# A change to a kernel

A Trainium2 kernel in raw Bass. Each change is traced through the code before it is run; then its result is given, and at the end why.

## The inputs

From the reference program:

~~~python
D_MODEL = 1024
BATCH = 1
SEQ = 256
DEPTH = 4
CHUNK = 64
N_MIXERS = 3
EPS = 1e-6
N_FOX = (DEPTH + 2) // 3
N_S5 = (DEPTH + 1) // 3
N_POOL = DEPTH // 3
FOX_HEADS = 16
FOX_HEAD_DIM = D_MODEL // FOX_HEADS
Q_BLOCK = 128
FOX_IN = 3 * D_MODEL + FOX_HEADS
FORGET_BIAS_CENTER = 3.0
S5_GROUP = 16
S5_GROUPS = D_MODEL // S5_GROUP
S5_STATE = 64
S5_DT_MIN = 1e-3
S5_DT_MAX = 1e-1
POOL_WINDOWS = (2, 4, 8, 16)
POOL_GROUPS = len(POOL_WINDOWS)
POOL_WIDTH = D_MODEL // POOL_GROUPS
D_FF = -(-8 * D_MODEL // (3 * 256)) * 256
F32 = jnp.float32
DEPTH_2 = 2
ROPE_BASE = 10000.0
LN_EPS = 1e-5
NEG = -1e30
RET_HEADS = 4
RET_DIM = 64
RET_W = RET_HEADS * RET_DIM
MLA_HEADS = 8
MLA_NOPE = 64
MLA_ROPE = 32
MLA_V = 64
MLA_Q_RANK = 256
MLA_KV_RANK = 128
MLA_W = MLA_HEADS * MLA_V
MLSTM_HEADS = 4
MLSTM_DIM = 64
MLSTM_W = MLSTM_HEADS * MLSTM_DIM
MLSTM_CONV = 4
MIX_W = RET_W + MLA_W + MLSTM_W
D_IN = sum(IN_SIZES)
D_FF_2 = 2816
N_EXPERTS = 8
TOP_K = 2
D_FF_EXPERT = 3584
def setup_inputs(seed=0):
    out = dict(first_inputs(seed))
    for name, value in second_inputs(seed + 1).items():
        if name != "x":
            out[name + "_2"] = value
    return out
def setup_inputs(seed=0):
    import zlib
    import numpy as np
    out = dict(_drawn_inputs(seed))
    spreads = {}
    factors = {'s5_a_re': 62.792,
     'pool_b': 7.781,
     'ret_gn_w_2': 28.514,
     'mla_q_norm_w_2': 8.0,
     'mla_kv_norm_w_2': 8.0,
     'mlstm_conv_b_2': 8.0,
     'mlstm_b_i_2': 8.0,
     'mlstm_gn_w_2': 8.0,
     'ln1_w_2': 3.332,
     'ln1_b_2': 3.355,
     'ln2_w_2': 3.801,
     'ln2_b_2': 3.406}
    for name, (base, spread) in spreads.items():
        noise = np.random.default_rng([zlib.crc32(name.encode()), seed]).standard_normal(out[name].shape)
        drawn = base * np.exp(spread * noise) if base else spread * noise
        out[name] = jnp.asarray(drawn.astype(out[name].dtype))
    for name, factor in factors.items():
        out[name] = (out[name] * factor).astype(out[name].dtype)
    return out
~~~

## The kernel

This version passes the check below. Parts that the changes do not touch are left out, as marked.

~~~python
from contextlib import ExitStack
import numpy as np
import concourse.bass as bass
from concourse import mybir
P = 128
S = 256
TT = S // P
D = 1024
KD = D // P
DEPTH1 = 4
N_HEADS = 16
HD = 64
D_FF = 2816
# ... lines 14 to 25 left out
NEG = -1e30
RING = 3
PROB_X = 23552
SLOT = 6144
FC = 256
NSUB = FC // P
CAP = 88
EW = 896
ET = EW // P
ET_A = 4
# ... lines 36 to 41 stand in the diff
ALU = mybir.AluOpType
ACT = mybir.ActivationFunctionType
F32 = mybir.dt.float32
BF16 = mybir.dt.bfloat16
# ... lines 46 to 49 left out
def constant_table():
# ... lines 51 to 56 left out
    chunk = np.where(q < (k // 64 + 1) * 64, 0.0, NEG)
    late["mla_mask"] = np.concatenate([chunk, np.zeros((P, P)), chunk], 1)
    up = np.where(q >= k, 0.0, NEG)
# ... lines 60 to 107 left out
    at, out, n = {}, [], 0
    for part in (early, late):
# ... lines 110 to 132 left out
        self.count = {}
# ... lines 134 to 140 left out
    def up(self, name, n=1):
        self.count[name] = self.count.get(name, 0) + n
        return self.value(name)
# ... lines 144 to 146 left out
        reg, adds, before, rounds = self.loops.pop()
# ... lines 148 to 159 left out
def build(nc, inp, table, out):
# ... lines 161 to 163 left out
    with ctx:
        def sb(name, shape, dt=F32):
            return ctx.enter_context(nc.sbuf_tensor(name, shape, dt))
        def sem(name):
            return ctx.enter_context(nc.semaphore(name))
        ring = sb("ring", [P, RING, SLOT])
# ... lines 170 to 177 left out
        arena = sb("arena", [P, ARENA])
# ... lines 179 to 181 left out
        r_diag = sb("norm_scale_diagonal", [P, TT, P])
        r_cols = sb("norm_scale_columns", [P, S])
        heads_b = sb("heads_b", [P, 16])
        ps = ctx.enter_context(nc.psum_tensor("ps", [P, 8, 512], F32))
        def cst(name, p=P, lo=0, n=None):
            a, width = const_at[name]
            if a >= n_early:
                a += LATE_AT - n_early
                return arena[0:p, a + lo:a + (width if n is None else lo + n)]
            return const[0:p, a + lo:a + (width if n is None else lo + n)]
        ident = cst("ident")
        eps1, eps2, one = (small[:, 240 + i:241 + i] for i in range(3))
# ... lines 194 to 217 left out
        v_rows = cv(TT, D)
# ... lines 219 to 221 left out
        cv = Carve()
        cv(TT, D)
        silu = cv(2, NSUB * S)
        hid = cv(2, NSUB * S)
# ... lines 226 to 237 stand in the diff
        v_g = cv(8, GPT, CK, C5)
        k_all = cv(8, CK, C5)
        uT = cv(8, S)
        b_zip = cv(C5 + G5 * 2 * C5)
        cv.at = 25616
        s5p = cv(12, G5)
        a_re, a_im, dt5, mag, phi_hi, phi_lo, k_re, k_im, t0, t1, t2, t3 = (s5p[:, i, :] for i in range(12))
# ... lines 245 to 273 left out
        rowv = arena[:, 15360:17408].rearrange("p (a n) -> p a n", a=2)
# ... lines 275 to 321 left out
        loaded = [sem(f"slot_loaded{i}") for i in range(RING)]
        released = [sem(f"slot_released{i}") for i in range(RING)]
# ... lines 324 to 328 left out
        x_part = sem("x_quarters_ready")
        z_ready = sem("normalised_rows_ready")
        norm_loaded = sem("norm_vectors_loaded")
        gate_scaled = sem("gate_scaled")
        t_ready = sem("weight_sums_ready")
# ... lines 334 to 340 stand in the diff
        full_dve = sem("psum_full_for_dve")
        drained_act = sem("act_drained_psum")
        drained_dve = sem("dve_drained_psum")
        act_to_dve = sem("act_result_for_dve")
        dve_to_act = sem("dve_result_for_act")
        dve_to_pe = sem("dve_result_for_pe")
        act_step = sem("act_step_done")
        dve_step = sem("dve_step_done")
        gate_full = sem("gate_full")
        up_full = sem("up_full")
        silu_ready = sem("silu_ready")
        hid_ready = sem("hidden_ready")
# ... lines 353 to 369 left out
        rows_loaded = sem("row_vectors_loaded")
# ... lines 371 to 378 left out
        MAGIC = 1.5 * 2.0 ** 23
        PI = 3.1415925
        TWO_PI_HI, TWO_PI_LO = 6.28125, 2 * np.pi - 6.28125
        block = ctx.enter_context(nc.Block())
# ... lines 383 to 390 stand in the diff
            use = [0]
            sp.dma_start(x[:, :, :], inp["x"][0].rearrange("(t p) d -> p t d", p=P)).then_inc(x_loaded, 16)
            sp.dma_start(const[:, :], table[:, 0:n_early]).then_inc(const_loaded, 16)
            def slot_free():
                slot = use[0] % RING
                use[0] += 1
                if use[0] > RING:
                    sp.wait_ge(released[slot], t.up(f"released{slot}"))
                return slot
            def piece(w, c0, n, kt=KD):
                slot = slot_free()
                dst = ring[:, slot, 0:kt * n].rearrange("p (k n) -> p k n", n=n)
                src = w.rearrange("(k p) n -> p k n", p=P)[:, :, c0:c0 + n]
                cuts = [0, (kt + 2) // 3, (2 * kt + 2) // 3, kt] if kt > 2 else None
                if cuts:
                    for a, b in zip(cuts, cuts[1:]):
                        sp.dma_start(dst[:, a:b], src[:, a:b]).then_inc(loaded[slot], 16)
                else:
                    third = n // 4
                    for a, b in ((0, third), (third, 2 * third), (2 * third, n)):
                        sp.dma_start(dst[:, :, a:b], src[:, :, a:b]).then_inc(loaded[slot], 16)
            def chunk(gate, up, down, f0):
                slot = slot_free()
                for i, w in enumerate((gate, up)):
                    sp.dma_start(ring[:, slot, i * 2048:(i + 1) * 2048].rearrange("p (k n) -> p k n", n=FC),
                                 w.rearrange("(k p) n -> p k n", p=P)[:, :, bass.ds(f0, FC)]).then_inc(loaded[slot], 16)
                sp.dma_start(ring[:, slot, 4096:6144].rearrange("p (s n) -> p s n", n=D),
                             down[bass.ds(f0, FC), :].rearrange("(s p) n -> p s n", p=P)).then_inc(loaded[slot], 16)
            def ffn(key):
# ... lines 420 to 425 stand in the diff
                piece(w, 2048, 512)
                for c0 in (0, D, 512, D + 512):
                    piece(w, c0, 512)
                for c0 in (0, 512):
                    piece(inp["fox_w_out"][j], c0, 512)
            def s5():
                piece(inp["s5_w_in"][0], 0, 512)
                piece(inp["s5_w_in"][0], 512, 512)
                sp.wait_ge(taps_done, 1)
                for c0 in (0, D, 512, D + 512):
                    piece(inp["s5_w_glu"][0], c0, 512)
            def pool():
                piece(inp["pool_w"][0].rearrange("g c d -> (g c) d"), 0, S)
# ... lines 439 to 449 stand in the diff
                    piece(w, c0, n)
                piece(inp["mla_w_uq_2"][l], 0, 768, kt=2)
                piece(inp["mla_w_ukv_2"][l], 0, D, kt=1)
# ... lines 453 to 459 stand in the diff
                    for slot in PIECE_SLOTS[j]:
                        sp.wait_ge(released[slot], t.count[f"released{slot}"] + 1)
                else:
                    sp.wait_ge(z_ready, 4 * TT)
            def expert_stretch(gate, up, down, f0, first):
                def place(j):
                    if first:
                        place_free(j)
                    else:
                        sp.wait_ge(ex_released[j], t.up(f"ex_released{j}"))
# ... lines 470 to 479 left out
                sp.dma_start(pieces[5][:, 0:2 * D].rearrange("p (s n) -> p s n", n=D),
                             down[bass.ds(f0 + ET_A * P, 2 * P), :].rearrange("(p s) n -> p s n", s=2)).then_inc(ex_loaded[5], 16)
                sp.dma_start(pieces[5][:, 2 * D:3 * D], down[bass.ds(f0 + (ET - 1) * P, P), :]).then_inc(ex_loaded[5], 16)
            def moe_pass(b):
                for e in range(N_EXP):
                    gate, up, down = (inp[k][0, e] for k in ("moe_w_gate_2", "moe_w_up_2", "moe_w_down_2"))
                    done = 0
                    if b == e == 0:
                        expert_stretch(gate, up, down, 0, True)
                        done = 1
# ... lines 490 to 494 left out
            sp.wait_ge(overflow_ready, 1)
# ... lines 496 to 499 left out
            sp.wait_ge(out_ready, 1)
# ... lines 501 to 503 left out
        def _(act):
# ... lines 505 to 525 left out
            def then(ins):
                ins.then_inc(act_step, 1)
                act.wait_ge(act_step, t.up("act_step"))
            def drain(ins):
                ins.then_inc(drained_act, 1)
                return t.up("drained_act")
            def full():
                act.wait_ge(full_act, t.up("full_act"))
# ... lines 534 to 548 left out
            def ffn(beside=None, fast=True):
                for c in range(N_CH):
                    par = t.count.get("gate_full", 0) % 2
                    t.up("gate_full")
                    act.wait_ge(gate_scaled, t.up("gate_scaled"))
                    g = gu[:, par, 0, :] if fast else silu[:, par, :]
                    act.activation(g, g, ACT.Silu).then_inc(silu_ready, 1)
                    if beside:
                        beside(c)
# ... lines 558 to 688 left out
            def turned_z(base, w, b, l):
                for j in (0, 2):
# ... lines 691 to 695 left out
                    last = drain(ins)
                return last
            def hybrid(l):
# ... lines 699 to 766 left out
                for c in range(4):
                    name, dst = ("ret_gn_w_2", c) if c < 2 else ("mlstm_gn_w_2", 4 + c)
# ... lines 769 to 866 left out
        def _(pe):
            t = Tally()
            use = [0]
            holder = {}
            def take():
                slot = use[0] % RING
                use[0] += 1
                pe.wait_ge(loaded[slot], t.up(f"loaded{slot}", 48))
                return slot
            def claim(*banks):
                for b in banks:
                    if b in holder:
                        pe.wait_ge(*holder.pop(b))
            def to_act(ins, *banks):
                ins.then_inc(full_act, 1)
                tk = (drained_act, t.up("drained_act"))
# ... lines 883 to 885 left out
            def to_dve(ins, *banks):
                ins.then_inc(full_dve, 1)
                tk = (drained_dve, t.up("drained_dve"))
                for b in banks:
                    holder[b] = tk
                return tk
            done_with = []
            def release(slot):
                done_with.append(slot)
            def carry(ins):
                if done_with:
                    ins.then_inc(released[done_with.pop()], 1)
                return ins
            def to_x(ins, part, bank):
                ins.then_inc(full_dve, 1)
                holder[bank] = (x_part, 4 * t.count["ver"] - 7 + part)
# ... lines 902 to 938 left out
            def xT_ready(tks):
                for tk in tks[2:]:
                    pe.wait_ge(*tk)
# ... lines 942 to 954 left out
            def scale_cols(b):
                pe.wait_ge(dve_to_pe, t.up("dve_to_pe"))
                claim(b)
                return to_dve(pe.matmul(ps[:, b, 0:S], lhsT=cst("ones"), rhs=r_diag[:, :, :].rearrange("p i n -> p (i n)"),
                                        start=True, stop=True), b)
            def turn_z(base):
                tks = []
                for i in range(TT):
                    pe.wait_ge(z_ready, t.up("z_ready"))
                    for j in range(4):
                        claim(base + j)
                        for kk in range(2):
                            k = 2 * j + kk
                            ins = pe.transpose(ps[:, base + j, (kk * TT + i) * P:(kk * TT + i + 1) * P],
                                               x[:, i, k * P:(k + 1) * P], ident)
                            if k == i == 0:
                                carry(ins)
# ... lines 972 to 978 stand in the diff
                h_par = h_of(t.count["hid_ready"] % 2)
                w = ring[:, slot, 4096:6144].rearrange("p (s n) -> p s n", n=D)
                def one(s, i, h):
                    return pe.matmul(ps[:, 4 + 2 * i + h, :], lhsT=h_par[:, s * S + i * P:s * S + (i + 1) * P],
                                     rhs=w[:, s, h * 512:(h + 1) * 512], start=(c == s == 0),
                                     stop=(c == N_CH - 1 and s == NSUB - 1), skip_group_check=True)
                if c < N_CH - 1:
                    for s in range(NSUB):
                        for i in range(TT):
                            for h in range(2):
                                ins = one(s, i, h)
                    ins.then_inc(released[slot], 1)
                    return
                t.up("ver")
                for h in range(2):
# ... lines 994 to 1003 stand in the diff
                slots = []
                for c in range(N_CH + 1):
                    if c < N_CH:
                        if c >= 4:
                            pe.wait_ge(turned_kept, c - 3)
                        par = (t.up("chunk") - 1) % 2
                        slot = take()
                        slots.append(slot)
                        claim(2 * par, 2 * par + 1)
                        for half, full in ((0, gate_full), (1, up_full)):
                            w = ring[:, slot, half * 2048:(half + 1) * 2048].rearrange("p (k n) -> p k n", n=FC)
                            for s in range(NSUB):
                                ins = feats(ps[:, 2 * par + half, s * S:(s + 1) * S], w, s * P, P, xT,
                                            waits=waits if c == half == s == 0 else ())
                            ins.then_inc(full, 1)
                        if c == 0:
                            scale_cols(4)
                    if c >= 1:
                        pe.wait_ge(hid_ready, t.count["hid_ready"] + 1)
# ... lines 1023 to 1081 stand in the diff
                    slot, w = wslot(512)
                    for i in range(TT):
                        b = 2 * c + i
                        claim(b)
                        to_x(rows(ps[:, b, :], mixT, i, w, 0, 512, waits=waits if b == 0 else ()), b, b)
                    release(slot)
            def fox(j):
# ... lines 1089 to 1091 left out
                to_dve(feats(ps[0:16, 7, 0:S], w, 512, 16, xT, waits=[(0, waits[1]), (4, waits[3])]), 7)
# ... lines 1093 to 1195 left out
            def s5():
                waits = raw_xT((0, 1, 2, 3))
                for c in range(2):
                    slot, w = wslot(512)
                    for m in range(4):
# ... lines 1201 to 1207 left out
                        if m % 2 == 1:
                            tk = to_dve(ins, b)
# ... lines 1210 to 1213 left out
                for j in range(GPT):
# ... lines 1215 to 1222 left out
                    if j % 2:
                        tk = (to_act, to_dve)[j // 2 % 2](ins, j // 2)
# ... lines 1225 to 1293 left out
            def pool():
# ... lines 1295 to 1298 left out
                for j in range(4):
                    claim(j)
                    mix = cst(f"pool{WINDOWS[j]}")
                    for kk in range(2):
                        k = 2 * j + kk
                        o = ps[:, j, kk * S:(kk + 1) * S]
                        ins = pe.matmul(o, lhsT=xn[:, 0, k * P:(k + 1) * P], rhs=mix[:, 0:S], start=True, stop=False,
                                        skip_group_check=True)
# ... lines 1307 to 1325 left out
            def attend(pairs, scores, v_of, ahead=None, behind=None, bank=lambda h: 6 + h % 2, of_pair=None):
                pt = {}
                for i in range(pairs + 3):
# ... lines 1329 to 1344 left out
                    if i >= 3:
# ... lines 1346 to 1356 left out
                        old_tk, tk = (tk if h else None), to_dve(ins, b)
# ... lines 1358 to 1378 left out
            def hybrid(l, waits):
# ... lines 1380 to 1532 left out
                slots = [wslot(512) for _ in range(2)]
# ... lines 1534 to 1564 left out
            def moe_pass(nth):
# ... lines 1566 to 1590 left out
                def sweep(j, kh, b0, frees, full):
# ... lines 1592 to 1594 left out
                    for f in range(ET):
                        w_f = w_pairs[:, :, f // 2, f % 2] if f < ET - 1 else w[:, :, f * P:(f + 1) * P]
                        bank, c0 = b0 + f // ET_A, f % ET_A * CAP
# ... lines 1598 to 1605 left out
                def down(j, s0, n, frees):
                    pe.wait_ge(ex_loaded[j], t.up(f"ex_loaded{j}", EX_LOADS[j]))
                    pe.wait_ge(hid_ready, t.up("hid_ready"))
                    w = pieces[j].rearrange("p (s n) -> p s n", n=D)
                    for m in range(KD):
                        o = ps[:, 4 + m // 4, (m % 4) * CAP:(m % 4 + 1) * CAP]
                        for s in range(n):
                            for h in HALVES:
                                ins = pe.matmul(o[h], lhsT=w[:, s, m * P + h.start:m * P + h.stop],
                                                rhs=hid_e[:, (s0 + s) * CAP:(s0 + s + 1) * CAP], start=False, stop=False,
                                                skip_group_check=True)
                                if m == s == h.start == 0:
                                    ins.then_inc(ex_released[frees], 1)
                    return ins
# ... lines 1620 to 1633 left out
                with pe.Fori(0, N_EXP) as e:
# ... lines 1635 to 1640 left out
                    for b in (4, 5):
                        pe.matmul(ps[:, b, :], lhsT=zeros[0:1, 0:P], rhs=zeros[0:1, :], start=True, stop=False,
                                  skip_group_check=True)
# ... lines 1644 to 1688 left out
            pe.matmul(pos, lhsT=cst("before"), rhs=sel.rearrange("p i e -> p (i e)"), start=True, stop=False,
                      skip_group_check=True)
# ... lines 1691 to 1699 left out
        def _(dve):
            t = Tally()
            def then(ins):
                ins.then_inc(dve_step, 1)
                dve.wait_ge(dve_step, t.up("dve_step"))
# ... lines 1705 to 1707 left out
            def signal(which, n=1):
                signal_op().then_inc(which, n)
            def drain(ins):
                ins.then_inc(drained_dve, 1)
                return t.up("drained_dve")
            def full():
                dve.wait_ge(full_dve, t.up("full_dve"))
            def raw_xT(g, banks, sums=True):
                for j, b in enumerate(banks):
# ... lines 1717 to 1721 left out
                    if sums and j == 1:
                        dve.wait_ge(drained_dve, t.value("drained_dve"))
                        token_sums(early=True)
                if sums:
                    dve.wait_ge(drained_dve, t.value("drained_dve"))
                    token_sums(early=False)
            def token_sums(early):
                (a11, a12), (a21, a22) = xA
                tt = dve.tensor_tensor
                if early:
                    tt(S3, a11, a21, ALU.subtract).then_inc(s_ready, 1)
                    t.up("s_ready")
                    return
                for o, a, b, op in ((S1, a21, a22, ALU.add), (S2, S1, a11, ALU.subtract), (S4, a12, S2, ALU.subtract)):
                    tt(o, a, b, op).then_inc(s_ready, 1)
                    dve.wait_ge(s_ready, t.up("s_ready"))
            def weight_sums(c, nth):
                use = FAST_USE[nth] + c
                slot, par = use % RING, (N_CH * (nth + 1) + c) % 2
                dve.wait_ge(loaded[slot], 48 * (use // RING + 1))
                (b11, b12), (b21, b22) = blocks(slot)
                t3, t2, t4 = (t_sum[:, par, i] for i in range(3))
                tt = dve.tensor_tensor
                then(tt(t3, b22, b12, ALU.subtract))
                then(tt(b12, b12, b11, ALU.subtract))
# ... lines 1747 to 1752 stand in the diff
                for i in range(TT):
                    ins = dve.tensor_scalar(r_diag[:, i, :], ident, small[:, 6 + i:7 + i], None, ALU.mult)
                ins.then_inc(dve_to_pe, 1)
            def scale_cols(b):
                full()
                dve.wait_ge(drained_dve, drain(dve.tensor_copy(r_cols[:, :], ps[:, b, 0:S])))
# ... lines 1759 to 1769 left out
            def add_x(o, src, alpha):
                if alpha is None:
                    return dve.tensor_tensor(o, o, src, ALU.add)
                return dve.scalar_tensor_tensor(out=o, in0=o, scalar=alpha, in1=src, op0=ALU.mult, op1=ALU.add)
# ... lines 1774 to 1776 left out
            def add_down(alpha):
                for h in range(2):
                    for i in range(TT):
                        full()
                        ins = add_x(x[:, i, h * 512:(h + 1) * 512], ps[:, 4 + 2 * i + h, :], alpha)
                        if alpha is None:
                            ins.then_inc(x_part, 1)
                        else:
                            normalise(ins, i, h)
            def ffn_plain(beside):
                scale_cols(4)
                for c in range(N_CH):
                    par = t.count.get("up_full", 0) % 2
                    dve.wait_ge(gate_full, t.count.get("up_full", 0) + 1)
                    dve.tensor_tensor(two(silu[:, par, :]), two(ps[:, 2 * par, :]), r_two, ALU.mult).then_inc(gate_scaled, 1)
                    dve.wait_ge(up_full, t.up("up_full"))
                    then(dve.tensor_tensor(two(hid[:, par, :]), two(ps[:, 2 * par + 1, :]), r_two, ALU.mult))
                    dve.wait_ge(silu_ready, t.up("silu_ready"))
                    dve.tensor_tensor(hid[:, par, :], silu[:, par, :], hid[:, par, :], ALU.mult).then_inc(hid_ready, 1)
# ... lines 1796 to 1802 stand in the diff
                u2, u3, u4 = (u_sum[:, i] for i in range(3))
# ... lines 1804 to 1809 stand in the diff
                        weight_sums(1, nth)
                    dve.wait_ge(gate_full, t.count.get("up_full", 0) + 1)
                    then(dve.tensor_copy(u2, prod(bA, 0)))
                    tt(out(0, 0), u2, prod(bD, 0), ALU.add)
                    then(tt(u2, u2, prod(bA, 1), ALU.add))
                    dve.wait_ge(mid_full, t.up("mid_full"))
                    tt(u3, u2, prod(bB, 0), ALU.add)
                    then(tt(u4, u2, prod(bB, 1), ALU.add))
                    tt(out(1, 1), u3, prod(bB, 1), ALU.add)
                    dve.wait_ge(up_full, t.up("up_full"))
# ... lines 1820 to 1839 stand in the diff
                        full()
                        ins = add_x(x[:, i, c * 512:(c + 1) * 512], ps[:, banks[2 * c + i], :], alpha)
                        if alpha is None:
                            ins.then_inc(x_part, 1)
                        else:
                            normalise(ins, i, c)
            def fox(j):
# ... lines 1847 to 1852 left out
                dve.wait_ge(drained_dve, drain(ins))
# ... lines 1854 to 1867 left out
                then(dve.tensor_tensor_scan(negC[0:16, :], cst("ones", 16, 0, 1).to_broadcast([16, S]), f_buf[0:16, 3, :],
                                            0.0, ALU.mult, ALU.add))
                dve.tensor_copy(negC[HD:HD + 16, :], negC[0:16, :]).then_inc(dve_to_pe, 1)
                if j == 0:
                    s5_signs()
                def project(i):
# ... lines 1874 to 1876 left out
                    drain(dve.tensor_tensor(kT[:, i, :], ps[:, 7, S:2 * S], r_cols[:, :], ALU.mult))
# ... lines 1878 to 2021 left out
            def s5():
# ... lines 2023 to 2096 left out
                for c in range(2):
                    for i in range(TT):
                        full()
                        dve.wait_ge(act_to_dve, t.up("act_to_dve"))
                        b = 4 * c + i
                        tt = dve.tensor_tensor
                        dve.wait_ge(drained_dve, drain(tt(glu[:, 2 * c + i, :], glu[:, 2 * c + i, :], ps[:, b, :], ALU.mult)))
                        xs = x[:, i, c * 512:(c + 1) * 512]
# ... lines 2105 to 2120 stand in the diff
                    dve.wait_ge(act_to_dve, t.up("act_to_dve"))
                    then(dve.reciprocal(small[:, 6 + i:7 + i], small[:, 4 + i:5 + i]))
                    dve.tensor_scalar(xn[:, i, :], x[:, i, :], small[:, 6 + i:7 + i], None, ALU.mult).then_inc(dve_to_pe, 1)
                for i in range(TT):
                    ins = dve.tensor_tensor(x[:, i, :], x[:, i, :], rowv[:, 0, :], ALU.add)
# ... lines 2126 to 2132 left out
                dve.wait_ge(drained_dve, t.value("drained_dve"))
                weight_sums(0, 1)
                mix_out(banks=(4, 5, 6, 7))
            dve.memset(zeros[:, :], 0.0).then_inc(hid_ready, 1)
# ... lines 2137 to 2143 left out
            dve.wait_ge(drained_dve, drain(dve.tensor_copy(vec[:, 0:VEC_TOTAL], ps[:, 7, 0:VEC_TOTAL])))
# ... lines 2145 to 2160 left out
            def normalise(ins, i, h):
                dve.wait_ge(drained_dve, drain(ins))
                then(dve.bn_stats(small[:, 36 + 12 * i + 6 * h:42 + 12 * i + 6 * h], x[:, i, h * 512:(h + 1) * 512]))
                if h:
                    dve.bn_aggr(small[:, 60 + 2 * i:62 + 2 * i], small[:, 36 + 12 * i:48 + 12 * i]).then_inc(dve_to_act, 1)
                    dve.wait_ge(act_to_dve, t.up("act_to_dve"))
                    then(dve.reciprocal(small[:, 6 + i:7 + i], small[:, 4 + i:5 + i]))
                    dve.tensor_scalar(x[:, i, :], x[:, i, :], small[:, 60 + 2 * i:61 + 2 * i], small[:, 6 + i:7 + i],
                                      ALU.subtract, ALU.mult).then_inc(z_ready, 1)
# ... lines 2170 to 2193 left out
                def then(ins):
                    ins.then_inc(late_step, 1)
                    dve.wait_ge(late_step, t.up("late_step"))
# ... lines 2197 to 2246 left out
                then(dve.tensor_tensor_scan(g[:, 3, :], cst("ones", 4, 0, 1).to_broadcast([4, S]), g[:, 7, :], 0.0,
                                            ALU.mult, ALU.add))
# ... lines 2249 to 2415 left out
            lg, mx, ixf, oh1, oh2, sel, gate, posm, wgt, dif = (route[:, i] for i in range(10))
# ... lines 2417 to 2455 left out
~~~

## The check

Each version is built for the chip and then run in the instruction-level simulator with its race detector on. The run must end, and the outputs must be finite and agree with the reference within bounds. A version can fail by a data race, a semaphore race, a deadlock, NaN or inf, wrong values, a read of memory that it has not written, or a refusal by the build. The simulator fills memory that was never written with NaN and refuses most reads of bytes that still belong to an earlier tile.

## Change 1, to the kernel above

~~~diff
--- before.py
+++ after.py
@@ -36,6 +36,11 @@
 ET_B = ET - ET_A
 NCK, CK = 32, 8
 ARENA = 26384
+N_CH = D_FF // FC
+DOWN_LOADS = [range(1)] + [range(a, a + 2) for a in range(1, N_CH, 2)]
+FFN_USE = N_CH + len(DOWN_LOADS)
+HID_SLOT = FFN_USE - 3
+POOL_USE = 8 + N_CH + 6 + FFN_USE
 LATE_AT = 17408
 HALVES = (slice(0, 64), slice(64, 128))
 PASSES = -(-S // CAP)
@@ -226,12 +231,22 @@
         gu = arena[:, cv.at - 4 * NSUB * S:cv.at].rearrange("p (a u n) -> p a u n", a=2, u=2)
         t_sum = cv(2, 3 * 2 * 4 * P).rearrange("p a (t u k n) -> p a t u k n", t=3, u=2, k=4)
         u_sum = cv(3, 2 * P).rearrange("p a (u n) -> p a u n", u=2)
+        t_flat = t_sum.rearrange("p a t u k n -> p a t (u k n)")
+        h_sum = arena[:, 11008:11008 + 3 * N_CH * P].rearrange("p (t c n) -> p t c n", t=3, n=P)
         s_sum = arena[:, 13312:15360].rearrange("p (a k n) -> p a k n", a=4, k=4)
         S1, S2, S3, S4 = (s_sum[:, i] for i in range(4))
         xA = [[xT[:, 4 * h:4 * h + 4, i * P:(i + 1) * P] for h in range(2)] for i in range(TT)]
         def blocks(slot):
             w = ring[:, slot, 0:4096].rearrange("p (u k n) -> p u k n", u=2, n=FC)
             return [[w[:, :, 4 * h:4 * h + 4, f * P:(f + 1) * P] for f in range(2)] for h in range(2)]
+        def kept(use0, c, n=1):
+            at = 4096 + c % 4 * NSUB * S
+            return ring[:, (use0 + HID_SLOT + c // 4) % RING, at:at + n * NSUB * S]
+        def down_blocks(slot, n):
+            w = ring[:, slot, 0:n * NSUB * D].rearrange("p (q s n) -> p q s n", q=n, s=NSUB)
+            return [[w[:, :, s, h * 512:(h + 1) * 512] for h in range(2)] for s in range(2)]
+        def down_sums_at(par, n):
+            return (t_flat[:, par, i, 0:512 * n].rearrange("p (q n) -> p q n", n=512) for i in range(3))
         cv = Carve()
         cv(2 * TT * D)
         wT = cv(8, GPT, P)
@@ -334,7 +349,13 @@
         s_ready = sem("token_sums_ready")
         mid_full = sem("middle_products_full")
         prods_read = sem("products_read")
-        FAST_USE = [25, 37, 56, 76]
+        FAST_USE = [8 + N_CH + 6]
+        for between in (1, 8, 9):
+            FAST_USE.append(FAST_USE[-1] + FFN_USE + between)
+        down_full = sem("down_products_full")
+        down_read = sem("down_products_read")
+        sums_used = sem("down_weight_sums_used")
+        h_ready = sem("hidden_sums_ready")
         def x_at(ver):
             return (x_part, 4 * (ver - 1)) if 2 <= ver <= 9 else (x_ready, 1 if ver == 1 else ver - 8)
         full_act = sem("psum_full_for_act")
@@ -383,8 +404,6 @@
         gu1 = inp["ffn_w_gate_up"]
         FFNS = {("a", i): (gu1[i, :, 0:D_FF], gu1[i, :, D_FF:2 * D_FF], inp["ffn_w_down"][i]) for i in range(DEPTH1)}
         FFNS["b"] = (inp["ffn_w_gate_2"][0], inp["ffn_w_up_2"][0], inp["ffn_w_down_2"][0])
-        N_CH = D_FF // FC
-        POOL_USE = 8 + N_CH + 6 + N_CH
         @block.sync
         def _(sp):
             t = Tally()
@@ -420,6 +439,21 @@
                 gate, up, down = FFNS[key]
                 for c in range(N_CH):
                     chunk(gate, up, down, c * FC)
+            def ffn_two(key):
+                gate, up, down = FFNS[key]
+                for c in range(N_CH):
+                    slot = slot_free()
+                    dst = ring[:, slot, 0:4096].rearrange("p (u k n) -> p u k n", u=2, n=FC)
+                    g, u = (w.rearrange("(k p) n -> p k n", p=P)[:, :, c * FC:(c + 1) * FC] for w in (gate, up))
+                    sp.dma_start(dst[:, 0], g).then_inc(loaded[slot], 16)
+                    for k in (0, 4):
+                        sp.dma_start(dst[:, 1, k:k + 4], u[:, k:k + 4]).then_inc(loaded[slot], 16)
+                for cs in DOWN_LOADS:
+                    slot, n = slot_free(), NSUB * len(cs)
+                    dst = ring[:, slot, 0:n * D].rearrange("p (s n) -> p s n", n=D)
+                    w = down[cs[0] * FC:(cs[0] + len(cs)) * FC, :].rearrange("(s p) n -> p s n", p=P)
+                    for a, b, lo, hi in ((0, n // 2, 0, D), (n // 2, n, 0, 512), (n // 2, n, 512, D)):
+                        sp.dma_start(dst[:, a:b, lo:hi], w[:, a:b, lo:hi]).then_inc(loaded[slot], 16)
             def fox(j):
                 w = inp["fox_w_in"][j]
                 piece(w, 2560, 528)
@@ -439,11 +473,11 @@
             fox(0)
             ffn(("a", 0))
             s5()
-            ffn(("a", 1))
+            ffn_two(("a", 1))
             pool()
-            ffn(("a", 2))
+            ffn_two(("a", 2))
             fox(1)
-            ffn(("a", 3))
+            ffn_two(("a", 3))
             def hybrid(l):
                 w = inp["w_in_2"][l]
                 for c0, n in ((0, 512), (512, 512), (1440, 512), (1952, 520), (1024, 416)):
@@ -453,7 +487,7 @@
                 for c0 in (0, 512):
                     piece(inp["w_out_2"][l], c0, 512)
             hybrid(0)
-            ffn("b")
+            ffn_two("b")
             hybrid(1)
             def place_free(j):
                 if j < N_PIECES - 1:
@@ -972,7 +1006,7 @@
                         if i == TT - 1:
                             tks.append((2 * j, (to_act if j % 2 == 0 else to_dve)(ins, base + j)))
                 return tks
-            def down(c, slot, h_of, plain=True):
+            def down(c, slot, h_of):
                 if c == 0:
                     claim(4, 5, 6, 7)
                 pe.wait_ge(hid_ready, t.up("hid_ready"))
@@ -994,10 +1028,7 @@
                     for i in range(TT):
                         for s in range(NSUB):
                             ins = one(s, i, h)
-                        if plain:
-                            to_x(ins, 2 * h + i, 4 + 2 * i + h)
-                        else:
-                            to_dve(ins, 4 + 2 * i + h)
+                        to_x(ins, 2 * h + i, 4 + 2 * i + h)
                 release(slot)
             def ffn_plain(tks, beside):
                 waits = [(0, tks[1]), (4, tks[3])]
@@ -1023,59 +1054,94 @@
                         beside(c)
                         down(c - 1, slots[c - 1], lambda par: hid[:, par, :])
             def ffn(w11, w12, w22, banks=(0, 2, 1, 3), plain=True):
-                bA, bB, bD, bC = banks
                 turn0 = t.count.get("s_ready", 0)
                 t.up("s_ready", 4)
-                slots = []
-                for c in range(N_CH + 1):
-                    if c < N_CH:
-                        par = (t.up("chunk") - 1) % 2
-                        n = t.up("fast") - 1
-                        slot = take()
-                        slots.append(slot)
-                        if c == 0:
-                            for tk in w11:
-                                pe.wait_ge(*tk)
-                        else:
-                            pe.wait_ge(prods_read, n)
-                        (b11, b12), (b21, b22) = blocks(slot)
-                        t3, t2, t4 = (t_sum[:, par, i] for i in range(3))
-                        (a11, a12), (a21, a22) = xA
-                        def product(bank, at, x_of, w_of):
-                            if c == 0 and at == 0:
-                                claim(bank)
-                            for u in range(2):
-                                o = ps[:, bank, at + u * P:at + (u + 1) * P]
-                                for k in range(4):
-                                    for h in HALVES:
-                                        ins = pe.matmul(o[h], lhsT=w_of[:, u, k, h], rhs=x_of[:, k, :], start=(k == 0),
-                                                        stop=(k == 3))
-                                        carry(ins)
-                            return ins
-                        product(bA, 0, a11, b11)
-                        for tk in w12 if c == 0 else ():
+                use0 = use[0]
+                fast0 = t.count.get("fast", 0)
+                sums0 = t.count.get("t_ready", 0)
+                hid0 = t.count["hid_ready"]
+                (a11, a12), (a21, a22) = xA
+                for c in range(N_CH):
+                    par = (t.up("chunk") - 1) % 2
+                    t.up("fast")
+                    slot = take()
+                    bA, bB, bD, bC = banks if c % 2 == 0 else (4, 5, 6, 7)
+                    if c == 0:
+                        for tk in w11:
                             pe.wait_ge(*tk)
-                        product(bD, 0, a12, b21)
-                        pe.wait_ge(t_ready, n + 1)
-                        if c == 0:
-                            pe.wait_ge(s_ready, turn0 + 1)
-                        product(bB, 0, S3, t3)
-                        for tk in w22 if c == 0 else ():
-                            pe.wait_ge(*tk)
-                        product(bC, 0, a22, t4)
-                        if c == 0:
-                            pe.wait_ge(s_ready, turn0 + 3)
-                        product(bA, 2 * P, S2, t2).then_inc(gate_full, 1)
-                        product(bB, 2 * P, S1, b12).then_inc(mid_full, 1)
-                        if c == 0:
-                            pe.wait_ge(s_ready, turn0 + 4)
-                        product(bC, 2 * P, S4, b22).then_inc(up_full, 1)
-                        if c == 0 and plain:
-                            scale_cols(4)
-                    if c >= 1:
-                        down(c - 1, slots[c - 1], lambda par: gu[:, par, 0, :], plain)
-                for b in banks:
-                    holder[b] = (prods_read, t.count["fast"])
+                    elif c >= 2:
+                        pe.wait_ge(prods_read, fast0 + c - 1)
+                    (b11, b12), (b21, b22) = blocks(slot)
+                    t3, t2, t4 = (t_sum[:, par, i] for i in range(3))
+                    def product(bank, at, x_of, w_of):
+                        if c < 2 and at == 0:
+                            claim(bank)
+                        for u in range(2):
+                            o = ps[:, bank, at + u * P:at + (u + 1) * P]
+                            for k in range(4):
+                                for h in HALVES:
+                                    ins = pe.matmul(o[h], lhsT=w_of[:, u, k, h], rhs=x_of[:, k, :], start=(k == 0),
+                                                    stop=(k == 3))
+                                    carry(ins)
+                        return ins
+                    product(bA, 0, a11, b11)
+                    for tk in w12 if c == 0 else ():
+                        pe.wait_ge(*tk)
+                    product(bD, 0, a12, b21)
+                    pe.wait_ge(t_ready, sums0 + c + 1)
+                    if c == 0:
+                        pe.wait_ge(s_ready, turn0 + 1)
+                    product(bB, 0, S3, t3)
+                    for tk in w22 if c == 0 else ():
+                        pe.wait_ge(*tk)
+                    product(bC, 0, a22, t4)
+                    if c == 0:
+                        pe.wait_ge(s_ready, turn0 + 3)
+                    product(bA, 2 * P, S2, t2).then_inc(gate_full, 1)
+                    product(bB, 2 * P, S1, b12).then_inc(mid_full, 1)
+                    if c == 0:
+                        pe.wait_ge(s_ready, turn0 + 4)
+                    product(bC, 2 * P, S4, b22).then_inc(up_full, 1)
+                    release(slot)
+                    if c == 0 and plain:
+                        pe.wait_ge(dve_to_pe, t.up("dve_to_pe"))
+                        to_dve(carry(pe.matmul(ps[:, bD, S:2 * S], lhsT=cst("ones"),
+                                               rhs=r_diag[:, :, :].rearrange("p i n -> p (i n)"), start=True, stop=True)))
+                order = ((3, 5), (4, 4), (5, 6), (1, 0), (2, 1), (6, 2), (7, 3))
+                last_order = ((1, 0), (2, 1), (6, 2), (7, 3), (4, 4), (3, 5), (5, 6))
+                for n, cs in enumerate(DOWN_LOADS):
+                    last = n == len(DOWN_LOADS) - 1
+                    slot = take()
+                    (b11, b12), (b21, b22) = down_blocks(slot, len(cs))
+                    t3, t2, t4 = down_sums_at((t.count["chunk"] + N_CH + n) % 2, len(cs))
+                    pe.wait_ge(hid_ready, hid0 + cs[-1] + 1)
+                    pe.wait_ge(h_ready, t.count.get("h_ready", 0) + cs[-1] // 4 + 1)
+                    pe.wait_ge(t_ready, sums0 + N_CH + n + 1)
+                    if n == 0:
+                        pe.wait_ge(prods_read, fast0 + N_CH - 1)
+                    for which, bank in last_order if last else order:
+                        if n == 0 and bank == 0:
+                            pe.wait_ge(prods_read, fast0 + N_CH)
+                        for q, c in enumerate(cs):
+                            h = kept(use0, c).rearrange("p (f i n) -> p f i n", f=2, i=2)
+                            lhs, rhs = {1: (h[:, 0, 0], b11), 2: (h[:, 1, 0], b21), 3: (h_sum[:, 2, c], b22),
+                                        4: (h[:, 1, 1], t4), 5: (h_sum[:, 0, c], b12), 6: (h_sum[:, 1, c], t2),
+                                        7: (h[:, 0, 1], t3)}[which]
+                            ins = carry(pe.matmul(ps[:, bank, :], lhsT=lhs, rhs=rhs[:, q, :], start=(n == 0),
+                                                  stop=(last and q == len(cs) - 1), skip_group_check=True))
+                        if last:
+                            ins.then_inc(down_full, 1)
+                            holder[bank] = (down_read, t.up("down_read"))
+                    release(slot)
+                    if not last:
+                        ins.then_inc(sums_used, 1)
+                t.up("h_ready", 3)
+                t.up("t_ready", FFN_USE)
+                t.up("hid_ready", N_CH)
+                t.up("ver")
+                if not plain:
+                    t.up("drained_dve", 4)
+                holder[7] = (prods_read, t.count["fast"])
             def mix_out(waits):
                 t.up("ver")
                 for c in range(2):
@@ -1747,6 +1813,30 @@
                 then(tt(t2, b22, b12, ALU.subtract))
                 ins = tt(t4, b21, t2, ALU.subtract)
                 ins.then_inc(t_ready, 1)
+            def down_sums(n, nth):
+                use, cs = FAST_USE[nth] + N_CH + n, DOWN_LOADS[n]
+                slot = use % RING
+                dve.wait_ge(loaded[slot], 48 * (use // RING + 1))
+                if n >= 2:
+                    dve.wait_ge(sums_used, t.count.get("sums_used", 0) + n - 1)
+                (b11, b12), (b21, b22) = down_blocks(slot, len(cs))
+                t3, t2, t4 = down_sums_at((N_CH * (nth + 1) + 9 + n) % 2, len(cs))
+                tt = dve.tensor_tensor
+                then(tt(t3, b22, b12, ALU.subtract))
+                then(tt(b12, b12, b11, ALU.subtract))
+                then(tt(t2, b22, b12, ALU.subtract))
+                tt(t4, b21, t2, ALU.subtract).then_inc(t_ready, 1)
+            def hidden_sums(g, nth):
+                n = min(4, N_CH - 4 * g)
+                dve.wait_ge(hid_ready, 1 + N_CH * (nth + 1) + 4 * g + n)
+                h = kept(FAST_USE[nth], 4 * g, n).rearrange("p (c f i n) -> p c f i n", c=n, f=2, i=2)
+                h11, h12, h21, h22 = h[:, :, 0, 0], h[:, :, 1, 0], h[:, :, 0, 1], h[:, :, 1, 1]
+                s1, s2, s4 = (h_sum[:, i, 4 * g:4 * g + n] for i in range(3))
+                tt = dve.tensor_tensor
+                then(tt(s1, h21, h22, ALU.add))
+                tt(h21, h11, h21, ALU.subtract)
+                then(tt(s2, s1, h11, ALU.subtract))
+                tt(s4, h12, s2, ALU.subtract).then_inc(h_ready, 1)
             def scale_diag():
                 dve.wait_ge(act_to_dve, t.up("act_to_dve"))
                 then(dve.reciprocal(small[:, 6:8], small[:, 4:6]))
@@ -1796,7 +1886,6 @@
                     beside(c)
                 add_down(None)
             def ffn(nth, alpha=None, beside=None, banks=(0, 2, 1, 3)):
-                bA, bB, bD, bC = banks
                 tt = dve.tensor_tensor
                 def prod(bank, n):
                     return ps[:, bank, 2 * P * n:2 * P * (n + 1)].rearrange("p (u n) -> p u n", u=2)
@@ -1804,6 +1893,7 @@
                 for c in range(N_CH):
                     par = t.count.get("up_full", 0) % 2
                     g, u = gu[:, par, 0, :], gu[:, par, 1, :]
+                    bA, bB, bD, bC = banks if c % 2 == 0 else (4, 5, 6, 7)
                     def out(f, i):
                         return gu[:, par, :, f * S + i * P:f * S + (i + 1) * P]
                     if c == 0:
@@ -1820,20 +1910,68 @@
                     tt(out(1, 0), u4, prod(bC, 1), ALU.add)
                     tt(out(0, 1), u3, prod(bC, 0), ALU.add).then_inc(prods_read, 1)
                     dve.wait_ge(prods_read, t.up("prods_read"))
-                    if 0 < c < N_CH - 1:
-                        weight_sums(c + 1, nth)
+                    if c + 2 < N_CH:
+                        weight_sums(c + 2, nth)
+                    else:
+                        down_sums(c + 2 - N_CH, nth)
                     if alpha is None:
                         if c == 0:
-                            scale_cols(4)
+                            full()
+                            dve.wait_ge(drained_dve, drain(dve.tensor_copy(r_cols[:, :], ps[:, bD, S:2 * S])))
                         tt(two(g), two(g), r_two, ALU.mult).then_inc(gate_scaled, 1)
                         then(tt(two(u), two(u), r_two, ALU.mult))
                     else:
                         signal(gate_scaled, 1)
                     dve.wait_ge(silu_ready, t.up("silu_ready"))
-                    tt(g, g, u, ALU.mult).then_inc(hid_ready, 1)
-                    if beside:
-                        beside(c)
-                add_down(alpha)
+                    tt(kept(FAST_USE[nth], c), g, u, ALU.mult).then_inc(hid_ready, 1)
+                    if c in (4, 8):
+                        hidden_sums(c // 4 - 1, nth)
+                hidden_sums(2, nth)
+                for n in range(2, len(DOWN_LOADS)):
+                    down_sums(n, nth)
+                t.up("sums_used", len(DOWN_LOADS) - 1)
+                if beside:
+                    beside()
+                add_products(alpha)
+            def add_products(alpha):
+                tt = dve.tensor_tensor
+                v2, v3 = (gu[:, 0, i, :] for i in range(2))
+                quarter = [[x[:, i, h * 512:(h + 1) * 512] for h in range(2)] for i in range(TT)]
+                def product_full():
+                    dve.wait_ge(down_full, t.up("down_full"))
+                def done(ins, i, h):
+                    if alpha is None:
+                        ins.then_inc(x_part, 1)
+                    else:
+                        normalise(ins, i, h)
+                def read(ins):
+                    ins.then_inc(down_read, 1)
+                    dve.wait_ge(down_read, t.up("down_read"))
+                def mark_read():
+                    signal(down_read, 1)
+                    t.up("down_read")
+                product_full()
+                read(dve.tensor_copy(v2, ps[:, 0, :]))
+                then(add_x(quarter[0][0], v2, alpha))
+                product_full()
+                done(tt(quarter[0][0], quarter[0][0], ps[:, 1, :], ALU.add), 0, 0)
+                mark_read()
+                product_full()
+                read(tt(v2, v2, ps[:, 2, :], ALU.add))
+                then(add_x(quarter[0][1], v2, alpha))
+                product_full()
+                read(tt(v3, v2, ps[:, 3, :], ALU.add))
+                then(add_x(quarter[1][0], v3, alpha))
+                then(add_x(quarter[1][1], v3, alpha))
+                product_full()
+                done(tt(quarter[1][0], quarter[1][0], ps[:, 4, :], ALU.add), 1, 0)
+                mark_read()
+                product_full()
+                read(tt(quarter[0][1], quarter[0][1], ps[:, 5, :], ALU.add))
+                product_full()
+                done(tt(quarter[0][1], quarter[0][1], ps[:, 6, :], ALU.add), 0, 1)
+                done(tt(quarter[1][1], quarter[1][1], ps[:, 6, :], ALU.add), 1, 1)
+                mark_read()
             def mix_out(alpha=None, banks=(0, 1, 2, 3)):
                 for c in range(2):
                     for i in range(TT):
@@ -2105,16 +2243,15 @@
                         tt(xs, xs, glu[:, 2 * c + i, :], ALU.add).then_inc(x_part, 1)
                     if c == 0:
                         weight_sums(0, 0)
-            def pool_weights(c):
-                if c == N_CH - 1:
-                    dve.wait_ge(rows_loaded, t.up("rows_loaded", 32))
-                    slot, uses = POOL_USE % RING, POOL_USE // RING + 1
-                    dve.wait_ge(loaded[slot], 48 * uses)
-                    w = ring[:, slot, 0:2048].rearrange("p (g k n) -> p g k n", g=4, k=2)
-                    by_group = rowv[:, 1, :].rearrange("p (g n) -> p g n", g=4).unsqueeze(2).to_broadcast([P, 4, 2, S])
-                    then(dve.tensor_tensor(w, w, by_group, ALU.mult))
-                    then(dve.tensor_tensor(rowv[:, 0, :], rowv[:, 0, :], rowv[:, 1, :], ALU.mult))
-                    signal(dve_to_pe, 1)
+            def pool_weights():
+                dve.wait_ge(rows_loaded, t.up("rows_loaded", 32))
+                slot, uses = POOL_USE % RING, POOL_USE // RING + 1
+                dve.wait_ge(loaded[slot], 48 * uses)
+                w = ring[:, slot, 0:2048].rearrange("p (g k n) -> p g k n", g=4, k=2)
+                by_group = rowv[:, 1, :].rearrange("p (g n) -> p g n", g=4).unsqueeze(2).to_broadcast([P, 4, 2, S])
+                then(dve.tensor_tensor(w, w, by_group, ALU.mult))
+                then(dve.tensor_tensor(rowv[:, 0, :], rowv[:, 0, :], rowv[:, 1, :], ALU.mult))
+                signal(dve_to_pe, 1)
             def pool():
                 dve.wait_ge(late_loaded, 16)
                 for i in range(TT):
~~~

### Trace

1. Hunks in order.
   - Constants: N_CH = 11; DOWN_LOADS is [0], [1,2], [3,4], [5,6], [7,8], [9,10], six loads; FFN_USE = 17; HID_SLOT = 14; POOL_USE = 42.
   - Views: t_flat over t_sum, h_sum in the arena, kept() and down_blocks() in the ring, down_sums_at().
   - Semaphores down_full, down_read, sums_used and h_ready; FAST_USE is rebuilt.
   - SP: ffn_two replaces ffn for four feed-forwards.
   - PE: down loses its `plain` argument; ffn uses all eight banks, then seven down products.
   - DVE: down_sums, hidden_sums, add_products; pool_weights is called once.

2. Ring counts. FAST_USE = 25, 25+17+1 = 43, 43+17+8 = 68, 68+17+9 = 94. The old list was 25, 37, 56, 76 with 11 uses each, so the gaps 1, 8, 9 agree. Each load still gives three increments of 16, in both loops of ffn_two. For pool, 25+17 = 42 equals POOL_USE.

3. Does keeping hidden rows in the ring collide with loads? kept() uses columns 4096 to 6144 of slots (use0+14+c//4)%3. Gate/up loads fill 0:4096, and down loads fill at most 4·1024 = 4096. The next users of those slots are use0+17, +18 and +19, which wait for the releases of down loads n = 3, 4 and 5. Hidden chunks 0-3 are last read in n = 2, chunks 4-7 in n = 4, chunks 8-10 in n = 5. The releases cover every read, so this closes.

4. Are the hid_ready counts right? DVE's memset gives 1 and the plain feed-forward 11, so hidden_sums(0,0) waits 1+11+4 = 16, and group 2 has n = 3, giving 1+11+11 = 23. PE waits hid0+cs[-1]+1 with hid0 = 12. The counts agree.

5. Where does h_sum lie? `h_sum = arena[:, 11008:11008 + 3 * N_CH * P]` covers 11008 to 11008+4224 = 15232. Its three planes are 1408 wide: s1 at 11008:12416, s2 at 12416:13824, s4 at 13824:15232. The next line reads `s_sum = arena[:, 13312:15360]`, four planes of 512: S1 at 13312, S2 at 13824, S3 at 14336, S4 at 14848. So the s4 plane for chunks 0-3, at 13824:14336, is exactly S2. Are the token sums dead by then?

6. They are not. PE runs `product(bB, 0, S3, t3)`, `product(bA, 2 * P, S2, t2)`, `product(bB, 2 * P, S1, b12)` and `product(bC, 2 * P, S4, b22)` in every chunk, c = 0 to 10. DVE calls hidden_sums when `c in (4, 8)`, so group 0 runs after chunk 4 and executes `tt(s4, h12, s2, ALU.subtract).then_inc(h_ready, 1)`, which overwrites S2. token_sums computes S2 once, before the feed-forward.

7. Does any wait order those accesses? For c = 6 PE waits `pe.wait_ge(prods_read, fast0 + c - 1)`, that is five chunks read. DVE raises that count inside its chunk 4, before the silu wait and before hidden_sums(0). The other waits in chunk 6, loaded[slot] and t_ready sums0+7, are met no later than that iteration: weight_sums(6) runs right after prods_read of chunk 4. PE waits on h_ready only in the down loop. On the DVE side, hidden_sums(0) waits for hid_ready alone, which DVE itself raised. So PE's chunk 6 read of S2 and DVE's write are unordered. PE's stream is separate from DVE's and only semaphores join them, as the Trainium skill's architecture overview states.

8. The consequence beyond ordering: chunks 7 to 10 multiply t2 by hidden sums in place of S2, giving finite wrong products. Group 1, after chunk 8, writes s4 for c = 4-7 at 14336:14848, which is S3, while chunks 9 and 10 still need it. Its s2 plane for c = 7 is at 13312:13440, inside S1.

9. Do the parities of the down sums agree? PE uses `(t.count["chunk"] + N_CH + n) % 2`. After the plain run and the first fast one chunk is 22, so n = 0 gives 33 % 2 = 1. DVE uses `(N_CH * (nth + 1) + 9 + n) % 2` = 20 % 2 = 0. Check against weight_sums: (11+c)%2 equals PE's (t.up-1)%2, so the base counts agree. PE therefore reads the other half. For n = 0 it reads t4 of half 1 under t_ready sums0+12, while down_sums(1) writes half 1 after chunk 10 with no sums_used wait (`if n >= 2`). This is a second unordered pair.

10. Is the scale matmul in bank bD safe? It writes columns 256:512 of that bank after up_full, while DVE, released by gate_full, may read `prod(bD, 0)` in the same bank. DVE's read of bD is not waited for by PE. The skill's PSUM page says different addresses of one bank and quadrant still collide, so this is a further possible conflict.

11. Do the down banks hang? n = 0 waits for prods_read fast0+10, which covers the last chunk in banks 4-7 (c = 9), and waits fast0+11 before bank 0. The order starts 5, 4, 6, so this holds. down_sums(n) for n >= 2 waits for sums_used n-1, raised by PE at the end of load n-2, whose t_ready was already given. hidden_sums(2) precedes those. pool_weights needs load 42, which needs the release of n = 3; all its inputs are already issued by DVE. No cycle appears.

12. add_products waits for down_full per bank in last_order 0, 1, 2, 3, 4, 5, 6, and reads those banks in the same order. down_read totals seven on both sides. Operands are fp32 with at most one PSUM input each, so the instructions are legal.

13. Ranking. The earliest fault is the h_sum overlap at S2, at chunk 4 of the first fast feed-forward: no wait orders DVE's write with PE's chunk 6 read on any schedule. The parity mismatch comes later and is also a race. Wrong values would follow as well, but the race detector is expected to speak before outputs are compared. The forecast is a data race in the arena.

Verdict before the run: it fails with a data race (chance of passing: 3 in 100).

### Result

The version was refused by the build.

~~~text
AssertionError: I-5286: 2 semaphore updates (slot_released1, psum_full_for_dve) on one instruction; bass accepts 1. The compiler would reject psum_full_for_dve. Put psum_full_for_dve on a later instruction.
  line 1440, in _: ffn_raw((2, 3, 0, 1), (2, 3, 0, 1))
  line 1437, in ffn_raw: ffn(tks[0:1], tks[2:3], tks[3:4], banks)
  line 1108, in ffn: to_dve(carry(pe.matmul(ps[:, bD, S:2 * S], lhsT=cst("ones"),
  line 921, in to_dve: ins.then_inc(full_dve, 1)
~~~

## Trying a fix

The message names the scale matmul of `ffn` at c = 0. `release(slot)` queues the slot, `carry` then attaches `slot_released1`, and `to_dve` attaches `psum_full_for_dve` to the same instruction, which accepts one update. The change added both that release and the wrapper `carry`. The next chunk's first product can carry the release. The existing `scale_cols` has no `carry`; called with bank 7 on both engines it also avoids the bank of step 10. Steps 5 to 9 hold behind this refusal and would fail the next run, so they are mended too. Hidden sums reach columns 13312 to 15232, which PE reads as S1 to S4 until chunk 10, so all three groups must follow the chunk loop. PE's half is 22 + 11 + n, odd at n = 0, against DVE's even 20 + n, so N_CH leaves it.

~~~diff
--- before.py
+++ after.py
@@ -1105,7 +1105,5 @@
                     release(slot)
                     if c == 0 and plain:
-                        pe.wait_ge(dve_to_pe, t.up("dve_to_pe"))
-                        to_dve(carry(pe.matmul(ps[:, bD, S:2 * S], lhsT=cst("ones"),
-                                               rhs=r_diag[:, :, :].rearrange("p i n -> p (i n)"), start=True, stop=True)))
+                        scale_cols(7)
                 order = ((3, 5), (4, 4), (5, 6), (1, 0), (2, 1), (6, 2), (7, 3))
                 last_order = ((1, 0), (2, 1), (6, 2), (7, 3), (4, 4), (3, 5), (5, 6))
@@ -1114,5 +1112,5 @@
                     slot = take()
                     (b11, b12), (b21, b22) = down_blocks(slot, len(cs))
-                    t3, t2, t4 = down_sums_at((t.count["chunk"] + N_CH + n) % 2, len(cs))
+                    t3, t2, t4 = down_sums_at((t.count["chunk"] + n) % 2, len(cs))
                     pe.wait_ge(hid_ready, hid0 + cs[-1] + 1)
                     pe.wait_ge(h_ready, t.count.get("h_ready", 0) + cs[-1] // 4 + 1)
@@ -1917,6 +1915,5 @@
                     if alpha is None:
                         if c == 0:
-                            full()
-                            dve.wait_ge(drained_dve, drain(dve.tensor_copy(r_cols[:, :], ps[:, bD, S:2 * S])))
+                            scale_cols(7)
                         tt(two(g), two(g), r_two, ALU.mult).then_inc(gate_scaled, 1)
                         then(tt(two(u), two(u), r_two, ALU.mult))
@@ -1925,7 +1922,6 @@
                     dve.wait_ge(silu_ready, t.up("silu_ready"))
                     tt(kept(FAST_USE[nth], c), g, u, ALU.mult).then_inc(hid_ready, 1)
-                    if c in (4, 8):
-                        hidden_sums(c // 4 - 1, nth)
-                hidden_sums(2, nth)
+                for g in range(3):
+                    hidden_sums(g, nth)
                 for n in range(2, len(DOWN_LOADS)):
                     down_sums(n, nth)
~~~

The scale matmul now has one update, and chunk 1 carries the release. Bank 7 is claimed again only at chunk 1, after DVE's drain. The last `up_full` comes after every token-sum read, so the late hidden sums are ordered, and both engines use one half per down load. The `full_dve`, `drained_dve` and `h_ready` totals stay the same. What remains is a use of columns 11008 to 13312 in left-out lines, or another hidden race. A pass is somewhat likelier than not. Chance of passing: 60 in 100.

The patched version passed the check.

The run confirms that the build accepts the release and the scale product apart; the patched version was not run on a chip. The patch cures the fault. The moved groups, the half and bank 7 were not tested alone, and "would fail the next run" was never run. "must follow the chunk loop" holds for the printed layout only: group 0 needs 1536 columns, and a group-major `h_sum` keeps it below 13312. Given up is the overlap of groups 0 and 1 with the chunks.

## Why change 1 failed

The rule is the build's own: an instruction carries one semaphore update. The first matmul wrapped in `carry` after `release(slot)` takes the queued release, so that matmul must report nothing else. The passing kernel called `scale_cols(4)` without `carry`, and its `down` put the chunk's release on a down matmul. In the patched version the first matmul of chunk 1 takes it, since the other increments sit on the last matmul of a product.

On a chip. The build refuses this version, so no program exists and nothing reaches a chip.

The trace in hindsight. Step 10 examined the scale matmul only for its bank, and step 12 called the instructions legal after checking dtype and PSUM inputs of `add_products`. Neither counted the updates on `to_dve(carry(...))`. `carry` is conditional, and `done_with` was never followed. Step 13 ranked only run-time faults, although a build refusal comes before any run; its statement that the earliest fault is the `h_sum` overlap, and its forecast of a data race, are false.

The race of steps 5 to 8 is sound arithmetic but was never run. The patched version lacks it, since all three groups are formed after the chunk loop, when the last `up_full` has followed PE's reads of S1 to S4. The parity mismatch of step 9 is also real by count, 33 against 20, and is gone with `(t.count["chunk"] + n) % 2`. The bank conflict suspected in step 10 was not run either; the scale product now has bank 7, which chunk 1 claims only after the drain.

To carry over. When a change defers a release through a helper such as `carry`, follow the pending list to the next instruction that the helper wraps and count every `then_inc` that lands on it, because the builder accepts one semaphore update per instruction.
